# A change to a kernel

A Trainium2 kernel in raw Bass. Each change is traced through the code before it is run; then its result is given, and at the end why.

## The inputs

From the reference program:

~~~python
D_MODEL = 1024
BATCH = 1
SEQ = 128
DEPTH = 2
DEC_BATCH = 1
DEC_SEQ = 1024
PAST_LEN = 256
GRID_W = 64
N_EVEN = (DEPTH + 1) // 2
N_ODD = DEPTH // 2
MOD_CHUNKS = 6
EPS = 1e-6
CONV_DIM = D_MODEL // 2
CONV_W = 3
N_Q_HEADS = 8
N_KV_HEADS = 2
GQA_GROUP = N_Q_HEADS // N_KV_HEADS
HEAD_DIM = (D_MODEL // 2) // N_Q_HEADS
WINDOW = 128
ATTN_BLOCK = 128
ROPE_BASE = 10000.0
AB_IN = 3 * CONV_DIM + (N_Q_HEADS + 2 * N_KV_HEADS) * HEAD_DIM
AB_OUT = CONV_DIM + N_Q_HEADS * HEAD_DIM
GLA_HEADS = 4
GLA_DK = (D_MODEL // 2) // GLA_HEADS
GLA_DV = D_MODEL // GLA_HEADS
GLA_RANK = 16
GLA_GATE_NORM = 16.0
GLA_CHUNK = 64
GLA_IN = 2 * GLA_HEADS * GLA_DK + 2 * GLA_HEADS * GLA_DV + 2 * GLA_RANK
D_FF = 4 * D_MODEL
NEG_INF = -1e30
kernel_name = 'hybrid_diffusion_conv_swa_gla_step'
_drawn_inputs = setup_inputs
def setup_inputs(seed: int = 0) -> dict:
    key = jax.random.key(seed)
    ks = jax.random.split(key, 24)
    f32 = jnp.float32
    def nrm(k, shape, s):
        return jax.random.normal(k, shape, f32) * s
    return {
        'x_prompt': nrm(ks[0], (BATCH, SEQ, D_MODEL), 1.0),
        'x_sample': nrm(ks[1], (DEC_BATCH, DEC_SEQ, D_MODEL), 1.0),
        'cache_k': nrm(ks[2], (DEC_BATCH, N_EVEN, PAST_LEN, N_KV_HEADS, HEAD_DIM), 1.0),
        'cache_v': nrm(ks[3], (DEC_BATCH, N_EVEN, PAST_LEN, N_KV_HEADS, HEAD_DIM), 1.0),
        'state_fwd': nrm(ks[4], (DEC_BATCH, N_ODD, GLA_HEADS, GLA_DK, GLA_DV), 0.5),
        'state_bwd': nrm(ks[5], (DEC_BATCH, N_ODD, GLA_HEADS, GLA_DK, GLA_DV), 0.5),
        'c': nrm(ks[6], (DEC_BATCH, D_MODEL), 1.0),
        'c_ctx': nrm(ks[7], (D_MODEL,), 1.0),
        'mod_w': nrm(ks[8], (DEPTH, D_MODEL, MOD_CHUNKS * D_MODEL), D_MODEL ** -0.5),
        'mod_b': nrm(ks[9], (DEPTH, MOD_CHUNKS * D_MODEL), 0.02),
        'norm_g': 1.0 + nrm(ks[10], (DEPTH, 4, D_MODEL), 0.05),
        'ab_w_in': nrm(ks[11], (N_EVEN, D_MODEL, AB_IN), D_MODEL ** -0.5),
        'conv_w': nrm(ks[12], (N_EVEN, CONV_W, CONV_DIM), CONV_W ** -0.5),
        'attn_sink': nrm(ks[13], (N_EVEN, N_Q_HEADS), 1.0),
        'ab_w_out': nrm(ks[14], (N_EVEN, AB_OUT, D_MODEL), AB_OUT ** -0.5),
        'gla_w_in': nrm(ks[15], (N_ODD, D_MODEL, GLA_IN), D_MODEL ** -0.5),
        'gla_gate_w': nrm(ks[16], (N_ODD, 2, GLA_RANK, GLA_HEADS * GLA_DK), GLA_RANK ** -0.5),
        'gla_gate_b': nrm(ks[17], (N_ODD, 2, GLA_HEADS * GLA_DK), 0.1),
        'gla_norm_g': 1.0 + nrm(ks[18], (N_ODD, GLA_DV), 0.05),
        'gla_w_out': nrm(ks[19], (N_ODD, GLA_HEADS * GLA_DV, D_MODEL), (GLA_HEADS * GLA_DV) ** -0.5),
        'mlp_w1': nrm(ks[20], (DEPTH, D_MODEL, D_FF), D_MODEL ** -0.5),
        'mlp_w2': nrm(ks[21], (DEPTH, D_FF, D_MODEL), D_FF ** -0.5),
    }
def setup_inputs(seed=0):
    import zlib
    import numpy as np
    out = dict(_drawn_inputs(seed))
    spreads = {}
    factors = {'cache_k': 3.552,
     'cache_v': 3.131,
     'state_fwd': 25.86,
     'state_bwd': 29.274,
     'attn_sink': 8.0,
     'gla_norm_g': 8.595}
    for name, (base, spread) in spreads.items():
        noise = np.random.default_rng([zlib.crc32(name.encode()), seed]).standard_normal(out[name].shape)
        drawn = base * np.exp(spread * noise) if base else spread * noise
        out[name] = __import__('jax').numpy.asarray(drawn.astype(out[name].dtype))
    for name, factor in factors.items():
        out[name] = (out[name] * factor).astype(out[name].dtype)
    return out
~~~

## The kernel

This version passes the check below. Parts that the changes do not touch are left out, as marked.

~~~python
from contextlib import ExitStack, contextmanager
import numpy as np
import concourse.bass as bass
from concourse import mybir
ALU = mybir.AluOpType
ACT = mybir.ActivationFunctionType
F32 = mybir.dt.float32
F32R = mybir.dt.float32r
U8 = mybir.dt.uint8
AX_X = mybir.AxisListType.X
P = 128
D = 1024
DC = D // P
TILES = 9
# ... lines 15 to 17 left out
GN = GT * P
# ... lines 19 to 23 left out
HD = 64
# ... lines 25 to 28 left out
GH = 4
DV = 256
# ... lines 31 to 33 left out
GATE_NORM = 16.0
LEVELS = [64, 32, 16, 8, 4, 2, 1]
SLOTS = 4
# ... lines 37 to 46 left out
    def last(self, sem, lag=0):
# ... lines 48 to 51 left out
    def next(self, sem, n=1):
# ... lines 53 to 58 left out
        before = dict(self.n)
# ... lines 60 to 67 left out
def build(nc, io):
    base = 16512
    Q = TILES * D * 4
    RA, RB, RC, RD = (base + i * Q for i in range(4))
    RW = base + 4 * Q
    PANEL = D * 4
    RS = RW + 3 * SLOTS * PANEL
    RK = RS + 9248
    def at(name, shape, dt, offset):
        return nc.alloc_sbuf_tensor_at(name, shape, dt, offset=offset)
# ... lines 78 to 112 left out
    gq = at("gq", [P, TILES, GH, P], F32, RD)
    gk = at("gk", [P, TILES, GH, P], F32, RD + Q // 2)
# ... lines 115 to 146 left out
    st = [at(f"st{i}", [P, GH, DV], F32, w + 4096 * i) for i in range(2)]
    gap = [at(f"gap{i}", [P, 4, GH * P // 2], F32, o) for i, o in enumerate((w + 8192, w + 12288, w + 36864)[:3])]
    xx = [[at(f"xx{i}{x}", [P, GH, P], F32, w + 16384 + 4096 * i + 2048 * x) for x in range(2)] for i in range(2)]
    og = [at(f"og{i}", [P, D], F32, o) for i, o in enumerate((w + 45056, RS))]
# ... lines 151 to 153 left out
    att = [at(f"att{i}", [P, GH, P], F32, w + 32768 + 2048 * i) for i in range(2)]
    oo = [at(f"oo{i}", [P, D], F32, o) for i, o in enumerate((w + 36864, w + 32768))]
# ... lines 156 to 159 left out
    g_x = [at(f"g_x{i}", [P, TOK], F32, o) for i, o in enumerate((w + 32768, RA + 18432))]
    g_l = at("g_l", [P, TOK], F32, w + 37376)
# ... lines 162 to 167 stand in the diff
    rs4 = at("rs4", [P, TILES, 2, GH], F32, RK + 6304)
    k = RK
# ... lines 170 to 184 left out
    og_d = io["og_scratch"]
    with ExitStack() as ctx:
        ps = ctx.enter_context(nc.psum_tensor("ps", [P, 8, 512], F32))
        psf = ps[:, :, :].rearrange("p b n -> p (b n)")
        def sem(name):
            return ctx.enter_context(nc.semaphore(name))
# ... lines 191 to 259 left out
        og_out = [sem(f"og_out{i}") for i in range(2)]
        sp_gate = sem("sp_gate")
        og_in = [sem(f"og_in{i}") for i in range(2)]
# ... lines 263 to 272 left out
        d_ready = sem("d_ready")
        e_ready = sem("e_ready")
        xt_ready = sem("xt_ready")
        gram_ready = sem("gram_ready")
        gram_taken = sem("gram_taken")
        diag_ready = sem("diag_ready")
        khn_t = sem("khn_t")
        khn_ready = sem("khn_ready")
        ob_ready = sem("ob_ready")
        ob_taken = sem("ob_taken")
        upd_ready = sem("upd_ready")
        st_ready = sem("st_ready")
        st_in = sem("st_in")
        st_out = sem("st_out")
        o_ready = sem("o_ready")
        o_sum = sem("o_sum")
        o_sq = sem("o_sq")
        o_rcp = sem("o_rcp")
        o_gate = sem("o_gate")
        o_nrm = sem("o_nrm")
        ot_ready = sem("ot_ready")
        gm_hi = sem("gm_hi")
# ... lines 295 to 300 stand in the diff
        ROUNDS = 2 * KINDS - 2
        LATE = ROUNDS * DC
# ... lines 303 to 311 left out
        MIXED = [(g, part) for g in range(GROUPS) for part in (1, 0)]
        MIX_CHUNKS = tuple(range(CC, DC)) + tuple(range(CC))
# ... lines 314 to 319 stand in the diff
            return [0] if b == 0 else [x for x in (b - 1, b, b + 1) if 1 <= x < TILES]
        def pair_of_unit(u):
# ... lines 322 to 383 left out
        def _(sp):
            T = Tally()
            sp.dma_start(rows3[0:DC, :], io["c_ctx"].rearrange("(r n) -> r n", n=P)).then_inc(cond_in, 16)
            sp.dma_start(rows3[DC:2 * DC, :], io["c"].rearrange("b (r n) -> (b r) n", n=P)).then_inc(cond_in, 16)
            sp.dma_start(ident[:], io["c_ident"]).then_inc(cond_in, 16)
            sp.sem_inc(pan_used, SLOTS - 1)
            fed = [0]
            def feed(pieces, slot=None):
# ... lines 392 to 394 left out
                sp.wait_ge(pan_used, T.next(pan_used))
                sp.sem_inc(sp_gate, 1)
                for lo, up, c0, c1, src in pieces:
                    dst = p_raw[s][lo:up, c0:c1] if c1 == DC else p_raw[s][lo:up, :, c0:c1]
                    sp.dma_start(dst, src).then_inc(pan_in[s], 16)
# ... lines 400 to 423 left out
            def late_mod(k):
                if k >= MODS:
                    sp.wait_ge(modp_used, FIRST_USED + k - MODS + 1)
# ... lines 427 to 429 left out
                sp.dma_start(mod_p[k % MODS][:], src).then_inc(modp_landed[k % MODS], 16)
            def first_mod(b):
                sp.dma_start(mod_w[b][:], io["mod_w"][0][P * b:P * (b + 1), 0:2 * D]).then_inc(mod_landed[b], 16)
            def first_x(n):
                if n == 0:
                    sp.dma_start(x_in[:, 0, :], io["x_prompt"][0]).then_inc(first_in[0], 16)
                    sp.dma_start(x_in[:, 1:3, :], io["x_sample"][0, 0:2 * P].rearrange("(t p) d -> p t d", p=P)).then_inc(
# ... lines 437 to 453 left out
            for dst, src in ((cosT[:], io["c_cos"]), (sinT[:], io["c_sin"]), (rot[:], io["c_rot"])):
                sp.dma_start(dst, src).then_inc(rope_in, 16)
            for dst, src in ((kc_n[:], io["cache_k"][0, 0].rearrange("(t p) h d -> p t (h d)", p=P)),
                             (v_c[:], io["cache_v"][0, 0].rearrange("(t p) h d -> p t (h d)", p=P)),
                             (band[:, 0, :], io["c_band"][:, 0, :]), (band[:, 2, :], io["c_band"][:, 1, :])):
                sp.dma_start(dst, src).then_inc(att_in, 16)
# ... lines 460 to 467 left out
            sp.wait_ge(modp_used, FIRST_USED + LATE)
            sp.sem_inc(pan_used, 1)
            feed(out_rows(0, out_chunk(0, 3)))
            def load_x(layer, n):
                if layer == 0:
                    if n == 0:
                        sp.dma_start(xt[0][:, 0, :], io["x_prompt"][0]).then_inc(x_loaded[0], 16)
                        sp.dma_start(xt[0][:, 1:3, :], io["x_sample"][0, 0:2 * P].rearrange("(t p) d -> p t d", p=P)).then_inc(
# ... lines 476 to 479 left out
                else:
                    sp.dma_start(xt[1][:, 3 * n:3 * n + 3, :], x_d[3 * n:3 * n + 3].rearrange("t p d -> p t d")).then_inc(
                        x_loaded[n], 16)
            def out_panels(layer, first):
                for p in range(first, OP_PANELS):
                    feed(out_rows(layer, out_chunk(layer, p)))
                    if p in (5, 9, 13):
                        if p == 5 and layer == 0:
                            sp.wait_ge(mix_lo, PIECES)
# ... lines 489 to 515 left out
                feed([(0, P, 0, DC, gla[P * c:P * (c + 1), part * D:(part + 1) * D].rearrange("p (c n) -> p c n", n=P))])
            sp.wait_ge(g_sum, 2 * GH)
# ... lines 518 to 523 stand in the diff
            sp.wait_ge(upd_ready, updates_done(2 * (TILES - 1)))
            feed(out_rows(1, 2))
            sp.wait_ge(o_ready, 2 * (TILES - 1))
            sp.wait_ge(st_out, 32)
            out_panels(1, 3)
            mlp_panels(1)
            for t in range(6, TILES):
# ... lines 531 to 540 stand in the diff
                for level in range(NL):
                    if LEVELS[level] > 1:
                        out.append(("S", tile, level))
                    out.append(("M", tile, level))
                    if level == 1 and a:
                        out += closing(TURNS[a - 1])
                    if level == 2 and tile != 1:
                        out.append(("k1", tile, 0))
                if tile:
                    out.append(("q1", tile, 0))
            return out + closing(TURNS[-1])
        factor_at = {x: i for i, x in enumerate(factor_order())}
# ... lines 553 to 567 stand in the diff
            return x[:, 0:2, :].rearrange("p u (h n) -> p (u h) n", n=P)
        def halves(t, level):
            return t.rearrange("p h (b s n) -> p (h b) s n", s=2, n=LEVELS[level])
        E_BANK = (2, 7)
        def factor(m):
            return ps[:, E_BANK[m % 2], :].rearrange("p (h n) -> p h n", h=GH)
        def by_parity(m, s):
            return m[:, :, :].rearrange("p (m s) n -> p m s n", s=2)[:, :, s, :]
        def turned_o(s):
            return psf[:, 0:2 * 512].rearrange("p (m s n) -> p m s n", s=2, n=P)[:, :, s, :]
        def pool_gla(pool):
# ... lines 579 to 587 stand in the diff
                    ref = tot_b[:, tile].unsqueeze(2) if kind == "q1" else b[:, tile, :, P - 1:P]
                    nc.gpsimd.tensor_tensor(plain(out), b[:, tile], ref.broadcast_to([P, GH, P]), ALU.subtract).then_inc(d_ready, 1)
                    continue
                n = LEVELS[level]
# ... lines 592 to 594 left out
                if n > 1:
                    f_ref, b_ref = (y.unsqueeze(3).broadcast_to(f.shape) for y in (f_ref, b_ref))
                    nc.gpsimd.tensor_tensor(x[:, :, 0::2], f, f_ref, ALU.subtract)
                    nc.gpsimd.tensor_tensor(x[:, :, 1::2], b_ref, b, ALU.subtract).then_inc(d_ready, 1)
# ... lines 599 to 604 stand in the diff
            for n in range(GROUPS):
                pool.wait_ge(x_new, TILES + 3 * n + 3)
# ... lines 607 to 610 left out
            for tile in range(TILES):
                if tile:
                    pool.wait_ge(o_sum, tile)
                pool.wait_ge(og_in[tile % 2], 16 * (tile // 2 + 1))
                if tile >= 2:
                    pool.wait_ge(ot_ready, tile - 1)
                nc.gpsimd.tensor_tensor(oo[tile % 2][:], o_b[tile][:], og[tile % 2][:], ALU.mult).then_inc(o_gate, 1)
# ... lines 618 to 620 left out
                nc.gpsimd.tensor_tensor(x, x, rs4[:, tile, 1, :].unsqueeze(2).broadcast_to([P, GH, DV]), ALU.mult).then_inc(o_nrm, 1)
# ... lines 622 to 632 left out
        def _(act):
# ... lines 634 to 650 left out
            def turn_take(bank, g, layer, kind, c, hi=None):
# ... lines 652 to 656 left out
                for out in ([h32[n % 2][:]] if hi is None else [h32[n % 2][:], hi]):
                    for lo, up, cond in conds(g):
                        last = nc.scalar.activation(out[:, lo * P:up * P], ps[:, bank, lo * P:up * P], ACT.Identity,
                                                    bias=mods[:, layer, kind, c, cond:cond + 1],
                                                    scale=mods[:, layer, kind + 1, c, cond:cond + 1])
                last.then_inc(tr_read, 1)
            def panel_split_hi(s, pieces=1, width=P):
                act.wait_ge(pan_in[s], T.next(pan_in[s], 16 * pieces))
                nc.scalar.activation(p_hi[s][:, :, 0:width], p_raw[s][:, :, 0:width], ACT.Copy).then_inc(pan_hi, 1)
# ... lines 666 to 674 left out
            def late_rows(q):
# ... lines 676 to 678 left out
                nc.scalar.activation(mod_r[:], ps[:, ROWS_BANK, 0:256], ACT.Copy).then_inc(mod_rows, 1)
            def unit_take(u):
                p, n = divmod(u, GROUPS)
                b = u % UNIT_BANKS
                cols = slice(GN * n, GN * (n + 1))
                src = ps[:, b, 0:GN]
                act.wait_ge(unit_done[b], u // UNIT_BANKS + 1)
                if p < 6:
                    dst = k_t[:, cols] if p == 0 else v_t[:, cols] if p == 1 else q_t[:, p - 2, cols]
                    nc.scalar.activation(dst, src, ACT.Copy, scale=1.0 if p < 2 else HD ** -0.5).then_inc(unit_read[b], 1)
                    return
                i, part = divmod(p - 6, 3)
                if part == 1:
# ... lines 692 to 695 left out
                    if n == 0:
                        nc.scalar.activation(u_cv[:, 1:P + 1], ps[:, b, 0:P], ACT.Copy)
                        nc.scalar.activation(u_cv[:, P + 3:GN + 3], ps[:, b, P:GN], ACT.Copy).then_inc(unit_read[b], 1)
                    else:
                        nc.scalar.activation(u_cv[:, GN * n + 3:GN * (n + 1) + 3], src, ACT.Copy).then_inc(unit_read[b], 1)
# ... lines 701 to 744 left out
            def mixed_hi(i):
                g, part = MIXED[i]
                cols = slice(GN * g, GN * (g + 1))
# ... lines 748 to 907 left out
            def qk_take(p, n):
                if p == 0:
# ... lines 910 to 912 left out
                    nc.scalar.activation(r_t[:, GN * n:GN * (n + 1)], ps[0:3 * ZR, b, 0:GN], ACT.Copy).then_inc(r_hi, 1)
                    T.add(part_read[b])
                else:
                    dst, scale = (gq, P ** -0.5) if p < 5 else (gk, 1.0)
# ... lines 917 to 942 left out
            def v_take(g):
                for t in range(GT):
                    act.wait_ge(acc_done[t], T.next(acc_done[t]))
                    nc.scalar.activation(gv[:, 3 * g + t, :], acc(t), ACT.Copy).then_inc(acc_read[t], 1)
                    T.add(acc_read[t])
            def og_take(g):
                for t in range(GT):
# ... lines 950 to 952 left out
                    if i >= 2:
                        act.wait_ge(og_out[i % 2], 16 * (i // 2))
                    nc.scalar.activation(og_s[i % 2][:], acc(t), ACT.Silu).then_inc(acc_read[t], 1)
                    act.wait_ge(acc_read[t], T.next(acc_read[t]))
                    act.dma_start(og_d[3 * g + t], og_s[i % 2][:]).then_inc(og_out[i % 2], 16)
# ... lines 958 to 965 left out
            def z_exp(i):
                act.wait_ge(g_neg, i + 1)
                nc.scalar.activation(g_l[:], g_l[:], ACT.Exp).then_inc(act_own, 1)
# ... lines 969 to 978 left out
            for q in range(2 * OP_PANELS):
# ... lines 980 to 983 left out
                if q == Z_FIRST - 4:
                    act.wait_ge(gla_in, 96)
                    for d in range(2):
                        nc.scalar.activation(gw_h[d][2 * ZR:3 * ZR, :], gw[d][2 * ZR:3 * ZR, :], ACT.Copy)
                        nc.scalar.activation(gw_r[d][0:2 * ZR, :], gw[d][0:2 * ZR, :], ACT.Copy).then_inc(gw_hi, 1)
# ... lines 989 to 999 left out
            def decays():
                act.wait_ge(g_sum, 2 * GH)
                nc.scalar.activation(dec[:, 0:TILES, :], bc_f[:, :, :, P - 1], ACT.Exp, scale=1 / GATE_NORM)
                nc.scalar.activation(dec[:, TILES:2 * TILES, :], tot_b[:], ACT.Exp, scale=1 / GATE_NORM).then_inc(dec_ready, 1)
            def exp_factor(kind, tile, level=0):
                m = factor_at[(kind, tile, level)]
                if m >= 2:
                    act.wait_ge(xt_ready, m - 1)
                else:
                    act.wait_ge(acc_read[(0, GT - 1)[m]], values_taken[(0, GT - 1)[m]])
                s = 1 / GATE_NORM
# ... lines 1011 to 1017 stand in the diff
                else:
                    r = gap_at[("g", tile, level)]
                    act.wait_ge(d_ready, r + 1)
                    n = LEVELS[level]
                    x = gap_of(r)[:, 0::3, :] if kind == "S" else gap_of(r)[:, 1:3, :]
# ... lines 1023 to 1028 stand in the diff
                turns[0] += 1
                act.wait_ge(khn_t, n + 1)
                if n >= 2:
                    act.wait_ge(upd_ready, updates_done(n - 1))
                nc.scalar.activation(khn[n % 2][:].rearrange("p h n -> p (h n)"), ps[:, bank, :], ACT.Copy).then_inc(khn_ready, 1)
            def o_take(a):
                act.wait_ge(ob_ready, a + 1)
                nc.scalar.activation(o_b[TURNS[a]][:], psf[:, 3 * 512:5 * 512], ACT.Copy).then_inc(ob_taken, 1)
            for a, tile in enumerate(TURNS):
                for level in range(NL):
                    if LEVELS[level] > 1:
                        exp_factor("S", tile, level)
                    exp_factor("M", tile, level)
                    if level == 0:
                        if a >= 2:
                            act.wait_ge(ob_ready, a - 1)
                        act.wait_ge(gram_ready, 8 * a + 1)
                        nc.scalar.activation(att[a % 2][:].rearrange("p h n -> p (h n)"), ps[:, 0, :], ACT.Copy,
                                             scale=2.0).then_inc(diag_ready, 1)
                    if level == 0 and a:
                        turn_take_k(3)
# ... lines 1050 to 1057 stand in the diff
                        act.wait_ge(st_ready, 1)
                        act.dma_start(io["new_state_bwd"][0, 0].rearrange("h k v -> k h v"), st[0][:]).then_inc(st_out, 16)
                    if level == 6 and a:
# ... lines 1061 to 1072 stand in the diff
                act.dma_start(og[tile % 2][:], og_d[tile]).then_inc(og_in[tile % 2], 16)
            def head_norm(tile):
                if tile:
                    act.wait_ge(o_sum, tile)
                for h in range(GH):
                    last = nc.scalar.activation(junk_n[:, h * DV:(h + 1) * DV], o_b[tile][:, h * DV:(h + 1) * DV], ACT.Square,
                                                accum_out=rs4[:, tile, 0, h:h + 1])
                own(last)
                nc.scalar.activation(rs4[:, tile, 1, :], rs4[:, tile, 0, :], ACT.Sqrt, bias=eps[:, 0:1],
                                     scale=1.0 / DV).then_inc(o_sq, 1)
            def gated_hi(tile):
                act.wait_ge(ot_ready, tile + 1)
# ... lines 1085 to 1096 stand in the diff
                head_norm(tile)
                if tile + 2 < TILES - 1:
                    turn_take_k((2, 7)[tile % 2])
                if tile and tile + 1 < TILES:
# ... lines 1101 to 1108 stand in the diff
            for t in range(GT):
                post_square(1, 1, 2, t)
            act.wait_ge(cache_out, 32)
            act.wait_ge(st_out, 32)
        @block.vector
        def _(dve):
# ... lines 1115 to 1128 left out
            def first_scale(g):
                for t in range(GT):
# ... lines 1131 to 1134 left out
                    V.tensor_scalar(x_in[:, i, :], x_in[:, i, :], r, None, ALU.mult).then_inc(xn_ready, 1)
# ... lines 1136 to 1177 left out
            def rope(r):
                x, cols = rope_piece(r)
# ... lines 1180 to 1182 left out
                V.tensor_tensor(rt2[:], ps[:, ROPE_BANK, :], sinT[:, cols], ALU.mult).then_inc(rope_read, 1)
# ... lines 1184 to 1187 left out
            def conv(u):
                i, part, n = (u - CONV_UNIT) // 9, (u - CONV_UNIT) // 3 % 3, u % GROUPS
                cols = slice(GN * n, GN * (n + 1))
                w = [vec2[:, 74 + CC * a + i:75 + CC * a + i] for a in range(3)]
                if part == 1:
# ... lines 1193 to 1197 left out
                    if n == 2:
# ... lines 1199 to 1202 left out
                        V.scalar_tensor_tensor(out=y_cv[:], in0=u_cv[:, 2:1156], scalar=w[2], in1=y_cv[:],
                                               op0=ALU.mult, op1=ALU.add).then_inc(conv_y, 1)
# ... lines 1205 to 1213 left out
            def maxima(p):
# ... lines 1215 to 1217 left out
                for u in range(2):
                    last = None
                    for i, tile in enumerate(own_tiles(b)):
                        if b and tile != b:
                            cols = s_bank(u)[:, (i + 2) * P:(i + 3) * P]
# ... lines 1223 to 1237 left out
            def mixed_lo(i):
                g, part = MIXED[i]
                cols = slice(GN * g, GN * (g + 1))
# ... lines 1241 to 1375 left out
            def r_lo(n):
                b = (0, 1, 8)[n] % PARTS
                cols = slice(GN * n, GN * (n + 1))
# ... lines 1379 to 1399 left out
            def z_neg(i):
# ... lines 1401 to 1403 left out
                V.scalar_tensor_tensor(out=g_l[:], in0=x, scalar=-1.0, in1=x, op0=ALU.mult, op1=ALU.min).then_inc(g_neg, 1)
# ... lines 1405 to 1440 left out
            dve.wait_ge(g_sum, 2 * GH)
            dve.wait_ge(acc_done[GT - 1], ACC_AFTER_GLA_IN)
            def scale(kind, tile, level=0):
                m = factor_at[(kind, tile, level)]
                a = TURNS.index(tile)
                dve.wait_ge(e_ready, m + 1)
                if kind in ("S", "M"):
                    if kind == "S" or LEVELS[level] == 1:
                        reader = 8 * a + 1 + level - 2 if level >= 2 else 8 * a - 1 - (level == 1)
                        if reader > 0:
                            dve.wait_ge(gram_ready, reader + 1)
                    out, x = xx[level % 2][0 if kind == "S" else 1][:], (gk if kind == "S" else gq)[:, tile]
                elif kind == "k1":
                    if a:
                        dve.wait_ge(khn_t, a)
                    out, x = kh[:], gk[:, tile]
                elif kind == "q1":
                    if a > 1:
                        dve.wait_ge(ob_ready, a)
# ... lines 1460 to 1474 stand in the diff
            def state_step(d, tile):
                dve.wait_ge(upd_ready, steps_done[0] + 1)
                if tile == 0:
                    V.tensor_copy(st[0][:].rearrange("p h v -> p (h v)"), psf[:, 5 * 512:7 * 512]).then_inc(st_ready, 1)
                else:
                    for h in range(GH):
                        last = V.scalar_tensor_tensor(out=st[1][:, h, :], in0=st[1][:, h, :],
                                                      scalar=dec[:, TILES * d + tile, h:h + 1],
                                                      in1=psf[:, 5 * 512 + DV * h:5 * 512 + DV * (h + 1)],
                                                      op0=ALU.mult, op1=ALU.add)
# ... lines 1485 to 1487 left out
            for a, tile in enumerate(TURNS):
                for level in range(NL):
# ... lines 1490 to 1498 stand in the diff
                            scale(*x)
                    if level == 2 and tile != 1:
                        scale("k1", tile)
                if a:
# ... lines 1503 to 1505 left out
                    if a == 2:
                        dve.wait_ge(st_in, 16)
                    state_step(1, TURNS[a - 1])
                if tile:
                    scale("q1", tile)
# ... lines 1511 to 1516 left out
            def forward_step(tile, pair):
                n = 2 * tile + pair
                dve.wait_ge(upd_ready, TILES - 1 + n + 1)
                if tile:
                    dve.wait_ge(o_ready, n - 1)
# ... lines 1522 to 1534 stand in the diff
            def gated_lo(tile):
                dve.wait_ge(gm_hi, tile + 1)
                for s in range(2):
                    last = V.scalar_tensor_tensor(out=by_parity(m_lo[tile], s), in0=turned_o(s), scalar=vec2[:, 72 + s:73 + s],
                                                  in1=by_parity(m_hi[tile], s).bitcast(F32), op0=ALU.mult, op1=ALU.subtract)
                last.then_inc(gm_lo, 1)
            dve.wait_ge(ob_taken, TILES)
            dve.wait_ge(st_out, 16)
            for tile in range(TILES):
                if tile >= 3:
                    gated_lo(tile - 3)
                if tile == 1:
                    dve.wait_ge(st_in, 32)
                if tile < TILES - 1:
                    forward_step(tile, 0)
                if tile:
                    dve.wait_ge(o_ready, 2 * tile)
                    V.tensor_tensor(o_b[tile][:], psf[:, 3 * 512:5 * 512], o_b[tile][:], ALU.add).then_inc(o_sum, 1)
# ... lines 1553 to 1559 stand in the diff
            out_stage(1)
            mlp(1)
# ... lines 1562 to 1564 left out
        def _(pe):
            T = Tally()
            M = nc.tensor
# ... lines 1568 to 1628 left out
            def scores(p):
# ... lines 1630 to 1642 left out
                for c0, first, m in runs:
                    for u in range(2):
                        rows = slice(HD * u, HD * (u + 1))
# ... lines 1646 to 1657 left out
            def output(p):
# ... lines 1659 to 1665 left out
                for i, (what, x) in enumerate(values):
                    for u in range(2):
                        cols = slice(HD * u, HD * (u + 1))
# ... lines 1669 to 1751 left out
            def rows_panel(s, lhs, begin, end, slots=(0, 1, 2), order=(0, 1, 2), before=None):
                for t in order:
# ... lines 1754 to 1761 left out
                    for x, w, edge in ((x_hi, p_hi, 0), (x_hi, p_lo, 1), (x_lo, p_hi, 2)):
                        for half in range(2):
                            cols = slice(512 * half, 512 * (half + 1))
# ... lines 1765 to 1946 left out
            def forward_update(tile, pair):
# ... lines 1948 to 1951 left out
                for h in range(2 * pair, 2 * pair + 2):
                    last = M.matmul(psf[:, 5 * 512 + DV * h:5 * 512 + DV * (h + 1)], khn[n % 2][:, h, :],
                                    gv[:, tile, DV * h:DV * (h + 1)], start=True, stop=True)
# ... lines 1955 to 1972 stand in the diff
                    pe.wait_ge(khn_ready, min(a + 1, TILES - 1))
                    if a == 1:
                        pe.wait_ge(st_in, 16)
                    if a >= 2:
                        pe.wait_ge(st_ready, a)
                for h in range(h0, h1):
                    o = psf[:, 3 * 512 + DV * h:3 * 512 + DV * (h + 1)]
                    last = M.matmul(o, att[a % 2][:, h, :], gv[:, tile, DV * h:DV * (h + 1)], start=True, stop=(tile == 0))
                    if tile:
                        last = M.matmul(o, qh[:, h, :], st[1][:, h, :], start=False, stop=True)
                if h1 == GH:
                    last.then_inc(ob_ready, 1)
            for a, tile in enumerate(TURNS):
                gram(a, 0, gk[:, tile], gq[:, tile])
                for level in range(NL):
                    pe.wait_ge(xt_ready, factor_at[("M", tile, level)] + 1)
# ... lines 1989 to 1992 left out
                    if 2 <= level < 6 and a:
                        att_out(a - 1, level - 2, level - 1)
                    if level == 6 and tile != 1:
                        pe.wait_ge(xt_ready, factor_at[("k1", tile, 0)] + 1)
                        if a:
                            pe.wait_ge(ob_taken, a)
                        else:
# ... lines 2000 to 2008 stand in the diff
                    pe.wait_ge(khn_ready, TILES - 1 + tile - 1)
                turn_k(gk[:, tile], (2, 7)[tile % 2])
            def from_state(tile, pair):
                pe.wait_ge(xt_ready, factor_at[("q0", tile, 0)] + 1)
                if tile == 1:
                    pe.wait_ge(ob_taken, TILES)
                    pe.wait_ge(st_in, 32)
                else:
# ... lines 2017 to 2023 stand in the diff
                pe.wait_ge(o_nrm, tile + 1)
# ... lines 2025 to 2036 stand in the diff
                        from_state(tile, pair)
                    if tile < TILES - 1:
# ... lines 2039 to 2074 left out
def kernel(**inputs):
# ... lines 2076 to 2080 left out
    io = {name: nc.dram_tensor(name, a.shape, mybir.dt.from_np(a.dtype), kind="ExternalInput").ap()
          for name, a in arrays.items()}
    for name, shape in _OUTS:
        io[name] = nc.dram_tensor(name, shape, F32, kind="ExternalOutput").ap()
    for name in ("x_scratch", "og_scratch"):
        io[name] = nc.dram_tensor(name, (TILES, P, D), F32, kind="Internal").ap()
# ... lines 2087 to 2089 left out
~~~

## The check

Each version is built for the chip and then run in the instruction-level simulator with its race detector on. The run must end, and the outputs must be finite and agree with the reference within bounds. A version can fail by a data race, a semaphore race, a deadlock, NaN or inf, wrong values, a read of memory that it has not written, or a refusal by the build. The simulator fills memory that was never written with NaN and refuses most reads of bytes that still belong to an earlier tile. The race detector takes semaphore waits and drains, with what follows from them, as order. Queue order serves between TensorE's matmuls and transposes, except in the row-tile case below; on another engine it does not order a compute instruction's write after an earlier compute instruction's read, whatever the distance. It also counts as data races, when nothing orders them, two engines on one PSUM bank and 32-partition quadrant, reads included; two matmuls from different row tiles of one tiling mode into one bank and quadrant; and two Pool instructions in which different Q7 cores both read or both write the same 16 partitions, the cores being counted from each operand's start partition. A wait on an engine's compute instruction covers its earlier compute instructions. Most reads of SBUF or PSUM bytes last written under another tensor's name are refused, padding included.

## Change 1, to the kernel above

~~~diff
--- before.py
+++ after.py
@@ -162,6 +162,7 @@
     gw = [at(f"gw{i}", [3 * ZR, GH * P], F32, o) for i, o in enumerate((w + 41984, RK + 3104))]
     gw_r = [at(f"gw_r{i}", [3 * ZR, GH * P], F32R, o) for i, o in enumerate((w + 41984, RK + 3104))]
     gw_h = [at(f"gw_h{i}", [3 * ZR, GH * P], F32R, w + 37376 + 2048 * i) for i in range(2)]
+    ek = at("ek", [P, GH, P], F32, RS + 4608)
     masks = at("masks", [P, len(LEVELS), P], F32, RS)
     tot_b = at("tot_b", [P, TILES, GH], F32, RS + 8704)
     dec = at("dec", [P, 2 * TILES, GH], F32, RS + 8864)
@@ -295,6 +296,9 @@
         gm_lo = sem("gm_lo")
         dec_ready = sem("dec_ready")
         gla_free = sem("gla_free")
+        wide_placed = sem("wide_placed")
+        ek_ready = sem("ek_ready")
+        k0_ready = sem("k0_ready")
         block = ctx.enter_context(nc.Block())
         N_CONST = 6
         O_BANK, TURN_BANK, ROWS_BANK, ROPE_BANK, KC_BANK = 3, 3, 2, 7, 5
@@ -314,6 +318,10 @@
         OUT_SLOTS = ((0, 1, 2), (3, 0, 1), (2, 0, 1))
         OUT_ORDER = ((0, 1, 2), (1, 2, 0), (1, 2, 0))
         OUT_USES = [sum(s.count(i) for s in OUT_SLOTS) for i in range(GT + 1)]
+        TURNS = [0] + list(range(TILES - 1, 0, -1))
+        NL = len(LEVELS)
+        WIDE = 2
+        FINE = NL - WIDE
         def updates_done(n):
             return n if n < TILES else TILES - 1 + 2 * (n - TILES + 1)
         def own_tiles(b):
@@ -518,6 +526,13 @@
             sp.dma_start(masks[:], io["c_masks"]).then_inc(mask_in, 16)
             sp.wait_ge(acc_done[GT - 1], ACC_AFTER_GLA_IN)
             sp.dma_start(st[1][:], io["state_bwd"][0, 0].rearrange("h k v -> k h v")).then_inc(st_in, 16)
+            sp.wait_ge(st_out, 16)
+            sp.dma_start(st[0][:], io["state_fwd"][0, 0].rearrange("h k v -> k h v")).then_inc(st_in, 16)
+            for i in range(2):
+                sp.wait_ge(og_out[i], 16 * ((TILES + 1 - i) // 2))
+            sp.dma_start(og[0][:], og_d[0]).then_inc(og_in[0], 16)
+            sp.wait_ge(gram_taken, FINE * TILES)
+            sp.dma_start(og[1][:], og_d[1]).then_inc(og_in[1], 16)
             sp.wait_ge(gla_free, 1)
             feed(out_rows(1, 0))
             feed(out_rows(1, 1))
@@ -531,10 +546,10 @@
                 sp.wait_ge(x_new, 27 + t + 1)
                 sp.dma_start(io["y_sample"][0, P * (t - 1):P * t], xt[1][:, t, :]).then_inc(y_last, 16)
             sp.wait_ge(y_last, 48)
-        TURNS = [0] + list(range(TILES - 1, 0, -1))
-        NL = len(LEVELS)
         def closing(tile):
-            return ([("k0", tile, 0)] if tile < TILES - 1 else []) + ([("q0", tile, 0)] if tile else [])
+            return [("q0", tile, 0)] if tile else []
+        def key_order():
+            return [tile for tile in TURNS if tile < TILES - 1]
         def factor_order():
             out = []
             for a, tile in enumerate(TURNS):
@@ -553,15 +568,20 @@
         FACTORS = len(factor_at)
         def gap_order():
             out = []
-            for kind, tile, level in factor_order():
-                if kind == "M":
+            for a, tile in enumerate(TURNS):
+                for level in range(NL):
                     out.append(("g", tile, level))
-                elif kind in ("k0", "q1"):
-                    out.append((kind, tile, 0))
+                    if level == 1 and a and TURNS[a - 1] in key_order():
+                        out.append(("k0", TURNS[a - 1], 0))
+                if tile:
+                    out.append(("q1", tile, 0))
+            out.append(("k0", TURNS[-1], 0))
             return out
         gap_at = {x: i for i, x in enumerate(gap_order())}
         def gap_user(kind, tile, level):
-            return factor_at[("M" if kind == "g" else kind, tile, level)]
+            if kind == "k0":
+                return ek_ready, key_order().index(tile) + 1
+            return e_ready, factor_at[("M" if kind == "g" else kind, tile, level)] + 1
         def gap_of(r):
             return gap[r % len(gap)]
         def plain(x):
@@ -579,9 +599,16 @@
             pool.wait_ge(g_sum, 2 * GH)
             pool.wait_ge(pan_used, SLOTS + FEEDS_TO_GLA - 2)
             gaps = gap_order()
+            def scale_keys(tile):
+                n = key_order().index(tile)
+                pool.wait_ge(ek_ready, n + 1)
+                pool.wait_ge(gram_ready, 8 * (TURNS.index(tile) + 1))
+                nc.gpsimd.tensor_tensor(gk[:, tile], gk[:, tile], ek[:], ALU.mult).then_inc(k0_ready, 1)
             for r, (kind, tile, level) in enumerate(gaps):
+                if kind == "g" and level == 4 and TURNS.index(tile) and TURNS[TURNS.index(tile) - 1] in key_order():
+                    scale_keys(TURNS[TURNS.index(tile) - 1])
                 if r >= len(gap):
-                    pool.wait_ge(e_ready, gap_user(*gaps[r - len(gap)]) + 1)
+                    pool.wait_ge(*gap_user(*gaps[r - len(gap)]))
                 out = gap_of(r)
                 if kind in ("k0", "q1"):
                     b = bc_b if kind == "q1" else bc_f
@@ -599,6 +626,7 @@
                 else:
                     nc.gpsimd.tensor_tensor(x[:, :, 1, :], b_ref, b[:, :, 0, :], ALU.subtract)
                     nc.gpsimd.tensor_tensor(x[:, :, 2, :], f[:, :, 1, :], f_ref, ALU.subtract).then_inc(d_ready, 1)
+            scale_keys(TURNS[-1])
         @block.gpsimd
         def _(pool):
             T = Tally()
@@ -1011,7 +1039,7 @@
                 out = factor(m)
                 if kind in ("k1", "q0"):
                     nc.scalar.activation(out, (bc_b if kind == "k1" else bc_f)[:, tile], ACT.Exp, scale=s).then_inc(e_ready, 1)
-                elif kind in ("q1", "k0"):
+                elif kind == "q1":
                     r = gap_at[(kind, tile, 0)]
                     act.wait_ge(d_ready, r + 1)
                     nc.scalar.activation(out, plain(gap_of(r)), ACT.Exp, scale=-s).then_inc(e_ready, 1)
@@ -1023,6 +1051,25 @@
                     y = out.rearrange("p h (b s n) -> p s (h b) n", s=2, n=n)
                     nc.scalar.activation(y, x.rearrange("p s (b n) -> p s b n", n=n), ACT.Exp,
                                          scale=-s if kind == "S" else s).then_inc(e_ready, 1)
+            def exp_keys(tile):
+                n, r = key_order().index(tile), gap_at[("k0", tile, 0)]
+                if n == 0:
+                    for i in range(2):
+                        act.wait_ge(og_out[i], 16 * ((TILES + 1 - i) // 2))
+                else:
+                    act.wait_ge(k0_ready, n)
+                act.wait_ge(d_ready, r + 1)
+                nc.scalar.activation(ek[:], plain(gap_of(r)), ACT.Exp, scale=-1 / GATE_NORM).then_inc(ek_ready, 1)
+            def place_wide(a, level):
+                n = LEVELS[level]
+                bank = (8 * a + 1 + level) % 2
+                act.wait_ge(gram_ready, 8 * a + 2 + level)
+                act.wait_ge(diag_ready, a + 1)
+                x = ps[:, bank, :].rearrange("p (h n) -> p h n", h=GH)
+                for b in range(P // n):
+                    rows, c = slice(n * b, n * (b + 1)), n * (b + 1 - 2 * (b % 2))
+                    last = nc.scalar.activation(att[a % 2][rows, :, c:c + n], x[rows, :, c:c + n], ACT.Copy)
+                last.then_inc(wide_placed, 1)
             turns = [0]
             def turn_take_k(bank):
                 n = turns[0]
@@ -1050,8 +1097,12 @@
                     if level == 1 and a:
                         for x in closing(TURNS[a - 1]):
                             exp_factor(*x)
+                        if TURNS[a - 1] in key_order():
+                            exp_keys(TURNS[a - 1])
                     if level == 2 and tile != 1:
                         exp_factor("k1", tile)
+                    if 1 <= level <= WIDE:
+                        place_wide(a, level - 1)
                     if level == 3 and a == 0:
                         decays()
                     if level == 2 and a == 2:
@@ -1061,12 +1112,14 @@
                         o_take(a - 1)
                 if tile:
                     exp_factor("q1", tile)
+            exp_keys(TURNS[-1])
             for x in closing(TURNS[-1]):
                 exp_factor(*x)
-            o_take(TILES - 1)
             act.wait_ge(xt_ready, FACTORS)
             act.sem_inc(gla_free, 1)
-            act.dma_start(st[1][:], io["state_fwd"][0, 0].rearrange("h k v -> k h v")).then_inc(st_in, 16)
+            turn_take_k(2)
+            turn_take_k(7)
+            o_take(TILES - 1)
             def load_og(tile):
                 if tile >= 2:
                     act.wait_ge(o_gate, tile - 1)
@@ -1085,12 +1138,6 @@
                 for s in range(2):
                     last = nc.scalar.activation(by_parity(m_hi[tile], s), turned_o(s), ACT.Copy, scale=vec2[:, 72 + s:73 + s])
                 last.then_inc(gm_hi, 1)
-            for i in range(2):
-                act.wait_ge(og_out[i], 16 * ((TILES + 1 - i) // 2))
-            load_og(0)
-            load_og(1)
-            turn_take_k(2)
-            turn_take_k(7)
             for tile in range(TILES):
                 if tile >= 2:
                     gated_hi(tile - 2)
@@ -1101,8 +1148,8 @@
                     load_og(tile + 1)
                 if tile == 1:
                     act.wait_ge(st_ready, TILES - 1 + 2)
-                    act.dma_start(io["new_state_fwd"][0, 0].rearrange("h k v -> k h v"), st[0][:]).then_inc(st_out, 16)
-                if tile >= TILES - 2:
+                    act.dma_start(io["new_state_fwd"][0, 0].rearrange("h k v -> k h v"), st[1][:]).then_inc(st_out, 16)
+                if tile < 2:
                     panel_hi()
             out_stage(1)
             mlp(1)
@@ -1460,15 +1507,15 @@
                     out, x = qh[:], gq[:, tile]
                 else:
                     dve.wait_ge(gram_ready, 8 * (a + 1))
-                    out = x = (gk if kind == "k0" else gq)[:, tile]
+                    out = x = gq[:, tile]
                 V.tensor_tensor(out, x, factor(m), ALU.mult).then_inc(xt_ready, 1)
             def place(a, level):
                 dve.wait_ge(gram_ready, 8 * a + 2 + level)
-                if level == 0:
-                    dve.wait_ge(diag_ready, a + 1)
+                if level == WIDE:
+                    dve.wait_ge(wide_placed, WIDE * (a + 1))
                     dve.wait_ge(mask_in, 16)
                 else:
-                    dve.wait_ge(gram_taken, NL * a + level)
+                    dve.wait_ge(gram_taken, FINE * a + level - WIDE)
                 V.copy_predicated(att[a % 2][:], masks[:, level, :].bitcast(mybir.dt.int32).unsqueeze(1).broadcast_to([P, GH, P]),
                                   ps[:, (8 * a + 1 + level) % 2, :].rearrange("p (h n) -> p h n", h=GH)).then_inc(gram_taken, 1)
             steps_done = [0]
@@ -1490,9 +1537,9 @@
                     if LEVELS[level] > 1:
                         scale("S", tile, level)
                     scale("M", tile, level)
-                    if level:
+                    if level > WIDE:
                         place(a, level - 1)
-                    elif a:
+                    elif level == 0 and a:
                         place(a - 1, NL - 1)
                     if level == 1 and a:
                         for x in closing(TURNS[a - 1]):
@@ -1522,13 +1569,13 @@
                 heads = range(2 * pair, 2 * pair + 2)
                 if tile == 0:
                     cols = slice(2 * DV * pair, 2 * DV * (pair + 1))
-                    V.tensor_copy(st[0][:].rearrange("p h v -> p (h v)")[:, cols],
+                    V.tensor_copy(st[1][:].rearrange("p h v -> p (h v)")[:, cols],
                                   psf[:, 5 * 512 + 2 * DV * pair:5 * 512 + 2 * DV * (pair + 1)]).then_inc(st_ready, 1)
                     return
                 if tile > 1:
                     dve.wait_ge(st_ready, TILES - 1 + n - 1)
                 for h in heads:
-                    last = V.scalar_tensor_tensor(out=st[1][:, h, :], in0=st[1][:, h, :], scalar=dec[:, tile, h:h + 1],
+                    last = V.scalar_tensor_tensor(out=st[0][:, h, :], in0=st[0][:, h, :], scalar=dec[:, tile, h:h + 1],
                                                   in1=psf[:, 5 * 512 + DV * h:5 * 512 + DV * (h + 1)],
                                                   op0=ALU.mult, op1=ALU.add)
                 last.then_inc(st_ready, 1)
@@ -1553,7 +1600,7 @@
                     root_inverse(tile - 1)
                 if tile < TILES - 1:
                     forward_step(tile, 1)
-                if tile >= TILES - 2:
+                if 1 <= tile <= 2:
                     panel_lo()
             gated_lo(TILES - 3)
             root_inverse(TILES - 1)
@@ -1955,18 +2002,20 @@
                 last.then_inc(upd_ready, 1)
             def gram(a, i, stationary, moving):
                 if i < 2 and a:
-                    pe.wait_ge(gram_taken, NL * a - 1 + i)
+                    pe.wait_ge(gram_taken, FINE * a - 1 + i)
                 elif i == 2:
                     pe.wait_ge(diag_ready, a + 1)
+                elif 2 < i < 3 + WIDE:
+                    pe.wait_ge(wide_placed, WIDE * a + i - 2)
                 elif i > 2:
-                    pe.wait_ge(gram_taken, NL * a + i - 2)
+                    pe.wait_ge(gram_taken, FINE * a + i - 2 - WIDE)
                 for h in range(GH):
                     last = M.matmul(ps[:, i % 2, h * P:(h + 1) * P], stationary[:, h, :], moving[:, h, :], start=True, stop=True)
                 last.then_inc(gram_ready, 1)
             def att_out(a, h0, h1):
                 tile = TURNS[a]
                 if h0 == 0:
-                    pe.wait_ge(gram_taken, NL * (a + 1))
+                    pe.wait_ge(gram_taken, FINE * (a + 1))
                     if a:
                         pe.wait_ge(ob_taken, a)
                         pe.wait_ge(xt_ready, factor_at[("q1", tile, 0)] + 1)
@@ -2000,9 +2049,8 @@
                             for t in range(GT):
                                 pe.wait_ge(acc_read[t], acc_uses[t])
                         turn_k(kh, 3)
-            att_out(TILES - 1, 0, GH)
             def turn_k0(tile):
-                pe.wait_ge(xt_ready, factor_at[("k0", tile, 0)] + 1)
+                pe.wait_ge(k0_ready, key_order().index(tile) + 1)
                 if tile == 0:
                     pe.wait_ge(xt_ready, FACTORS)
                 if tile >= 2:
@@ -2017,7 +2065,7 @@
                     pe.wait_ge(o_sum, tile - 1)
                     pe.wait_ge(st_ready, TILES - 1 + 2 * (tile - 1) + pair + 1)
                 for h in range(2 * pair, 2 * pair + 2):
-                    last = M.matmul(psf[:, 3 * 512 + DV * h:3 * 512 + DV * (h + 1)], gq[:, tile, h, :], st[1][:, h, :],
+                    last = M.matmul(psf[:, 3 * 512 + DV * h:3 * 512 + DV * (h + 1)], gq[:, tile, h, :], st[0][:, h, :],
                                     start=True, stop=True)
                 last.then_inc(o_ready, 1)
             def turn_o(tile):
@@ -2025,12 +2073,14 @@
                 if tile:
                     pe.wait_ge(gm_lo, tile)
                 else:
-                    pe.wait_ge(gram_taken, NL * TILES)
+                    pe.wait_ge(gram_taken, FINE * TILES)
                 for c in range(DC):
                     last = turn(psf[:, c * P:(c + 1) * P], oo[tile % 2][:, c * P:(c + 1) * P])
                 last.then_inc(ot_ready, 1)
+            att_out(TILES - 1, 0, 2)
             turn_k0(0)
             turn_k0(1)
+            att_out(TILES - 1, 2, GH)
             for tile in range(TILES):
                 for pair in range(2):
                     if tile:
~~~

### Trace

1. Inventory, in diff order.
- `ek` at RS+4608, 2048 bytes. Three semaphores are added. `TURNS`, `NL`, `WIDE=2` and `FINE=5` move up.
- SP gains the `state_fwd` load into `st[0]` on `st_in`, and the loads of `og[0]` and `og[1]`.
- `k0` leaves the factor list but stays a gap. Pool gains `scale_keys`.
- ACT gains `exp_keys` and `place_wide`. `gla_free` and `turn_take_k(2)`/`(7)` come before the last `o_take`, and ACT's own state and first og loads go.
- ACT sends `new_state_fwd` from `st[1]`. `panel_hi` runs at tiles 0 and 1, `panel_lo` at 1 and 2.
- DVE places only levels 2 to 6. Forward state is carried in `st[0]`.
- PE waits follow `FINE`, `wide_placed` and `k0_ready`. The last `att_out` is split around `turn_k0`.

2. `ek` space: RS+4608 to RS+6656. `masks` ends at RS+3584, `og[1]` at RS+4096, and `tot_b` begins at RS+8704. No overlap with these. ACT waits both `og_out` totals (80 and 64) before the first write. Pool reads it only after `ek_ready`, and each rewrite waits `k0_ready, n`. Closed.

3. `place_wide`, level 0: n=64; b=0 takes rows 0:64, columns 64:128; b=1 takes rows 64:128, columns 0:64. Level 1: n=32, row starts 0, 32, 64, 96, columns 32, 0, 96, 64. These are the off-diagonal partners of each block, the starts are quadrants, and the output is SBUF. The diagonal copy was earlier on ACT and `diag_ready, a+1` is waited. Legal and ordered.

4. PSUM banks of the grams.
- i=3 (bank 1) overwrites i=1 after `wide_placed, 2a+1`. i=4 (bank 0) overwrites i=2 after 2a+2. i=5 waits `gram_taken, 5a+1`, the placement of level 2, which was gram i=3.
- i=7 waits 5a+3, level 4, gram 5.
- Across turns, i=0 waits 5a-1: the fourth placement of the previous turn, level 5, gram 6. i=1 waits 5a, level 6, gram 7.
- DVE's first placement waits `wide_placed, 2(a+1)`, later ones `5a + level - 2`. The counts agree.

5. Keys. `key_order` is 0,7,6,...,1, eight tiles. Turn 1 level 1 makes `ek` for tile 0; Pool multiplies before the gap of level 4 after `gram_ready, 8`. Turn 2 has no key, since tile 8 is excluded. Turn 3 serves tile 7 after `k0_ready, 1` and `gram_ready, 24`. Last: tile 1 after `k0_ready, 7` and `gram_ready, 72`.
Can Pool and ACT wait in a circle? The gap for k0 is produced after level 1 of the turn and before Pool reaches level 4; ACT needs only that gap and the previous product. `gap_user` sends reuse of the k0 slot to `ek_ready`. No circle shows. The product on Pool is SBUF only.

6. `gla_free`: raised at `xt_ready, FACTORS`. The last factor is q0 of tile 1, whose scaling waits `gram_ready, 72`, so the `xx` readers are done. `att` is still read by the last `att_out`; `o_take(8)` waits `ob_ready, 9` before ACT reaches `panel_hi`. The placement of the panel slots is left out, so what early panels overlap stays open.

7. og loads. `og[1]` lies on `masks`; `gram_taken, 45` covers the last mask read. `og_in` gets one load per slot before the next, which ACT issues after `o_gate`. Closed.

8. `st_in`. Two loads raise it: SP's `st[1]` load to 16 and the `state_fwd` load to 32. Waits for 16 are PE's in `att_out(1, ...)` (`if a == 1: pe.wait_ge(st_in, 16)`), and DVE's `if a == 2`. Can the second load's increments meet a wait meant for the first? Formerly ACT issued the second after `xt_ready, FACTORS`, which follows DVE's wait of 16, so the first had landed.
Now SP issues it after `sp.wait_ge(st_out, 16)` only. SP itself never waits for `st_in`.

9. What lies behind `st_out` 16? ACT issues that store in turn 2 at level 2, after `act.wait_ge(st_ready, 1)`. `st_ready` 1 is `state_step(1, 0)` at the end of DVE's turn 1, which waits `upd_ready, 1` and no printed `st_in`. DVE's `st_in` wait stands after all levels of turn 2. PE's stands in `att_out(1, 0, 1)`, called at `level == 2` in turn 2.

10. Does anything ACT waits by then follow PE's wait?
- `place_wide(2, 1)` waits `gram_ready, 19`: gram 0 gives 17, level 0 18, level 1 19. That precedes PE's level 2 block.
- The diagonal wait is `ob_ready, 1`, from `att_out(0)`, which needs no `st_in`.
- The factors k1, S and M of level 2 wait `xt_ready, m-1`, hence DVE scalings up to level 2, whose gram waits reach 18.
- `exp_keys` is skipped in turn 2. `wait_ge(diag_ready, 3)` is ACT's own.

None follows `st_in` 16. Lines 1503 to 1505 are left out and could only add an unseen wait.

11. Consequence: nothing printed puts the landing of the `st[1]` load before the issue of the `st[0]` load. Sharing the SP queue does not help: the Trainium skill's DMA page says completion is not FIFO per issuing engine, and that two DMAs in flight on one semaphore can fill each other's count. PE's and DVE's wait for 16 can therefore be met by increments of either load, by order if not by usual timing. The data behind it, `st[1]`, is then also not ordered for PE's read.

12. `st[0]` as forward state: its store has landed before the load, by `st_out` 16. `new_state_fwd` from `st[1]`: tile 0's copy follows `ob_taken, 9`, so PE's reads of `st[1]` are over. `feed(out_rows(1, 2))` after `upd_ready` 24 would matter if it lay on `st[0]`, still read for tile 8; the slot is not printed.

13. Weighing: banks, key order and masks close. The finding that rests on printed lines is the shared `st_in`, in turn 2 and independent of values. The panel overlap is a weaker, later possibility. The forecast is a semaphore race on `st_in`.

Verdict before the run: it fails with a semaphore race (chance of passing: 30 in 100).

### Result

The version failed with a semaphore race.

~~~text
SemaphoreRace: SP (I-1254) increments semaphore 236:st_in from 16 to 32 and is not ordered after PE (I-18459)'s wait for it >= 16, which can be met by SP (I-1252) (incremented it to 16) and also by this update: on hardware the wait may pass after either.
~~~

## Trying a fix

Steps 8 to 11 found this fault. The message's I-1252 and I-1254 are SP's loads of `st[1]` and `st[0]`; I-18459 is PE's wait for 16. A repair must order the second load after the first's increments. A wait on SP does this for PE and DVE alike.

~~~diff
--- before.py
+++ after.py
@@ -528,4 +528,5 @@
             sp.dma_start(st[1][:], io["state_bwd"][0, 0].rearrange("h k v -> k h v")).then_inc(st_in, 16)
             sp.wait_ge(st_out, 16)
+            sp.wait_ge(st_in, 16)
             sp.dma_start(st[0][:], io["state_fwd"][0, 0].rearrange("h k v -> k h v")).then_inc(st_in, 16)
             for i in range(2):
~~~

The `st[0]` load is now issued only after all 16 increments of the `st[1]` load, so a wait for 16 can be met by the first load alone. The added wait depends only on a load SP issued earlier, so it closes no circle, and no count or space changes. What remains is a fault hidden behind the first: the early `gla_free` and panel splits may overlap live tiles, since the panel slots are not printed. Chance of passing: 72 in 100.

The patched version passed the check.

The run confirms that ordering the `st[0]` load after the first 16 increments clears the check; the patched version was not run on a chip. It cures the fault: a count of 16 now means that `st[1]` has landed. It gives up only the freedom of SP's second load, and what SP issues behind it, to go out before the first has landed. The feared panel overlap did not show. The try's word "must" was too strict: ordering the second load after PE's and DVE's waits for 16 would also have been enough.

## Why change 1 failed

For a wait for at least a count, an uncounted increment is safe if it is ordered after the wait, or after the increments that the wait counted. The Trainium skill's DMA page gives the reason to care: two DMAs in flight on one semaphore can fill each other's count.

Before the change, `act.wait_ge(xt_ready, FACTORS)` ordered the second load after the wait.

A chip could be harmed: PE might read `st[1]` before all of it has landed. The first load is issued earlier, but its issue does not put its landing before that read (not run on a chip).

The trace in hindsight. The forecast was right. Steps 8 to 11 decided it, and they hold. Step 1 is wrong in one detail without effect: `WIDE` and `FINE` are new and do not move up.

Steps 6 and 12 left open whether early output panels overlap `att` or `st[0]`, because the slot placement is not printed. The patched version keeps those feeds and clears the check, so the simulator finds no fault there. Step 10 noted that lines 1503 to 1505 were left out; the failing run shows that they add no order that helps.

To carry over. When a change adds or moves an increment on a shared semaphore, such as a DMA load's, check for each wait for a lower count that the increment is ordered after that wait, or after the increments that the wait counted. If it is ordered after neither, the count may no longer tell which work has finished.
